# A change to a kernel

A Trainium2 kernel in raw Bass. Each change is traced through the code before it is run; then its result is given, and at the end why.

## The inputs

From the reference program:

~~~python
D_MODEL = 1024
BATCH = 1
SEQ = 1024
DEPTH = 2
N_A = DEPTH // 2
N_B = DEPTH - N_A
N_HEADS = 16
HEAD_DIM = D_MODEL // N_HEADS
CONV_WIDTH = 3
D_FF = ((8 * D_MODEL // 3 + 255) // 256) * 256
DILATED_GROUPS = ((128, 1), (512, 4), (2048, 16))
BLOCK = 128
EPS = 1e-6
kernel_name = "yoco_shortconv_dilated_alibi_trunk"
_drawn_inputs = setup_inputs
def setup_inputs(seed: int = 0) -> dict:
    key = jax.random.key(seed)
    ks = jax.random.split(key, 12)
    f32 = jnp.float32
    nrm = lambda k, shape, fan_in: jax.random.normal(k, shape, f32) * (fan_in ** -0.5)
    return {
        "x": jax.random.normal(ks[0], (BATCH, SEQ, D_MODEL), f32),
        "norm_g": 1.0 + 0.05 * jax.random.normal(ks[1], (DEPTH, 4, D_MODEL), f32),
        "conv_in_w": nrm(ks[2], (N_A, D_MODEL, 3 * D_MODEL), D_MODEL),
        "conv_w": nrm(ks[3], (N_A, CONV_WIDTH, D_MODEL), CONV_WIDTH),
        "conv_out_w": nrm(ks[4], (N_A, D_MODEL, D_MODEL), D_MODEL),
        "kv_norm_g": 1.0 + 0.05 * jax.random.normal(ks[5], (D_MODEL,), f32),
        "kv_w": nrm(ks[6], (D_MODEL, 2 * D_MODEL), D_MODEL),
        "q_w": nrm(ks[7], (N_B, D_MODEL, D_MODEL), D_MODEL),
        "o_w": nrm(ks[8], (N_B, D_MODEL, D_MODEL), D_MODEL),
        "ffn_in_w": nrm(ks[9], (DEPTH, D_MODEL, 2 * D_FF), D_MODEL),
        "ffn_out_w": nrm(ks[10], (DEPTH, D_FF, D_MODEL), D_FF),
    }
def setup_inputs(seed=0):
    import zlib
    import numpy as np
    out = dict(_drawn_inputs(seed))
    spreads = {}
    factors = {}
    for name, (base, spread) in spreads.items():
        noise = np.random.default_rng([zlib.crc32(name.encode()), seed]).standard_normal(out[name].shape)
        drawn = base * np.exp(spread * noise) if base else spread * noise
        out[name] = __import__('jax').numpy.asarray(drawn.astype(out[name].dtype))
    for name, factor in factors.items():
        out[name] = (out[name] * factor).astype(out[name].dtype)
    return out
~~~

## The kernel

This version passes the check below. Parts that the changes do not touch are left out, as marked.

~~~python
from contextlib import ExitStack
import numpy as np
import concourse.bass as bass
from concourse import mybir
F32 = mybir.dt.float32
F32R = mybir.dt.float32r
BF16 = mybir.dt.bfloat16
F16 = mybir.dt.float16
I32 = mybir.dt.int32
ALU = mybir.AluOpType
ACT = mybir.ActivationFunctionType
P = 128
HALF = 512
EPS = 1e-6
# ... lines 15 to 23 left out
        self.sem = sem
        self.start = {}
        total = CREDIT
        for ph in PHASES:
            self.start[ph] = total
            total += per_phase.get(ph, 0)
    def at(self, phase, count):
        return self.sem, count + self.start[phase]
def trunk(nc, x, norm_g, conv_in_w, conv_w, conv_out_w, kv_norm_g, kv_w, q_w, o_w,
          ffn_in_w, ffn_out_w, out):
    _, SEQ, D = x.shape
    TT = SEQ // P
    KT = D // P
    DFF = ffn_out_w.shape[1]
    FT = DFF // P
    GROUPS = FT // 2
    HD = 64
    PAIRS = D // P
    STEPS = 2 * TT
    CHUNK = KT * P
    assert SEQ == D == 1024 and FT % 2 == 0 and FT >= 4
    ffn_chunks = 3 * FT
    chunks = {"conv_in": 3 * KT, "conv_out": KT, "ffn0": ffn_chunks, "attn": 3 * PAIRS,
              "oproj": KT, "ffn1": ffn_chunks}
    chunk0 = {}
    total = 0
    for ph in PHASES:
        chunk0[ph] = total
        total += chunks.get(ph, 0)
    CHUNKS = total
    with ExitStack() as ctx:
        sem = lambda name: ctx.enter_context(nc.semaphore(name))
        def place(names):
            made = {}
            with ExitStack() as scope:
                for name, shape, dt in names:
                    made[name] = scope.enter_context(nc.sbuf_tensor(name, [P, *shape], dt))
            return made
        keep = lambda name, shape, dt=F32: ctx.enter_context(nc.sbuf_tensor(name, [P, *shape], dt))
        mix_conv = place([("mix_conv", [KT, SEQ], F32)])["mix_conv"]
        x_lo = keep("x_lo", [KT, SEQ], F32R)
        x_hi = keep("x_hi", [KT, SEQ], F32R)
        resid = keep("resid", [TT, D])
        raw = keep("raw", [RAW_RING, CHUNK])
# ... lines 68 to 79 stand in the diff
        rstd2 = keep("rstd2", [TT])
        slope = keep("slope", [2])
        neg_max = keep("neg_max", [2])
        den = keep("den", [2])
# ... lines 84 to 91 stand in the diff
        att = place([("pt_hi", [2, SEQ], F32R), ("pt_lo", [2, SEQ], F32R),
                     ("q_hi", [SEQ], F32R), ("q_lo", [SEQ], F32R),
# ... lines 94 to 98 left out
        junk, xn, g_post, g_pre, acc = (ffn[n] for n in ("junk", "xn", "g_post", "g_pre", "acc"))
        hid_hi, hid_lo, hid, silu_gate = (ffn[n] for n in ("hid_hi", "hid_lo", "hid", "silu_gate"))
        psum = ctx.enter_context(nc.psum_tensor("banks", [P, 8, HALF], F32))
        bank = lambda b: psum[:, b, :]
# ... lines 103 to 107 left out
        post_in, pre_in = sem("post_in"), sem("pre_in")
        held, held_sp = sem("held"), sem("held_sp")
        spilled, x_back, stored = sem("spilled"), sem("x_back"), sem("stored")
        def signal(name, **per_phase):
            return Signal(sem(name), per_phase)
        every_norm = {f"norm{i}": TT for i in range(5)}
        with_post = {f"norm{i}": TT for i in range(1, 5)}
        with_pre = {f"norm{i}": TT for i in range(4)}
        turned = {**with_pre, "oturn": TT}
        half_done = signal("half_done", conv_in=3 * KT, ffn0=2 * FT, ffn1=2 * FT, attn=3 * PAIRS)
        chunk_done = signal("chunk_done", **chunks)
        tok_done = signal("tok_done", conv_out=2 * (TT - 1), oproj=2 * (TT - 1),
                          ffn0=GROUPS * (2 * TT - 1), ffn1=GROUPS * (2 * TT - 1))
# ... lines 121 to 123 left out
        p_turned = signal("p_turned", attn=STEPS * PAIRS)
        pv_done = signal("pv_done", attn=STEPS * PAIRS)
# ... lines 126 to 132 stand in the diff
        silu_done = signal("silu_done", ffn0=2 * FT, ffn1=2 * FT)
        hh_done = signal("hh_done", ffn0=2 * FT, ffn1=2 * FT)
# ... lines 135 to 138 left out
        exp_done = signal("exp_done", attn=STEPS * PAIRS)
        ph_done = signal("ph_done", attn=STEPS * PAIRS)
# ... lines 141 to 151 stand in the diff
        hl_done = signal("hl_done", ffn0=2 * FT, ffn1=2 * FT)
        add_done = signal("add_done", ffn0=GROUPS * 2 * TT, ffn1=GROUPS * 2 * TT)
# ... lines 154 to 157 left out
        q_lo_done = signal("q_lo_done", attn=2 * PAIRS)
        vv_lo = signal("vv_lo", attn=2 * PAIRS)
# ... lines 160 to 169 stand in the diff
        acc_zero = signal("acc_zero", ffn0=1, ffn1=1)
        w_scaled = signal("w_scaled", attn=chunks["attn"] + 2)
        o_ready = signal("o_ready", attn=STEPS * PAIRS)
        def grant(eng, *signals):
            for s in signals:
# ... lines 175 to 188 stand in the diff
        RUN = 3
        PER_HALF = 3 * KT
# ... lines 191 to 195 left out
        SCORE, PROB, OUT, VTURN, PROJ = 0, 2, 4, 5, 6
        @block.sync
        def _(sp):
# ... lines 199 to 257 left out
            for t in range(TT):
                sp.wait_ge(*x_new.at("norm4", t + 1))
                sp.dma_start(out[0, t * P:(t + 1) * P, :], resid[:, t, :]).then_inc(stored, 16)
            sp.wait_ge(stored, 16 * TT)
        @block.tensor
        def _(pe):
            grant(pe, half_done, chunk_done, tok_done, xt_turned, v_turned, s_done, p_turned,
# ... lines 265 to 295 stand in the diff
                    last = q == KT // 2 - 1
# ... lines 297 to 304 stand in the diff
                            mm = pe.matmul(bank(t), a[:, 2 * q + k, t * P:(t + 1) * P],
                                           w[:, slot, k * HALF:(k + 1) * HALF],
                                           start=(q == 0 and i == 0),
                                           stop=(last and i == len(passes) - 1))
                        if t == TT - 1:
# ... lines 310 to 342 stand in the diff
                        t, h = o // 2, o % 2
                        pe.wait_ge(*add_done.at(ph, g * (2 * TT) + (o - 3)))
                        passes = [(a, w, j) for a, w in ((hid_hi, w_hi), (hid_hi, w_lo),
                                                        (hid_lo, w_hi)) for j in range(2)]
                        for i, (a, w, j) in enumerate(passes):
                            mm = pe.matmul(bank(4 + o % 4), a[:, j, t * P:(t + 1) * P],
                                           w[:, a_slot(n + j), h * HALF:(h + 1) * HALF],
                                           start=(i == 0), stop=(i == len(passes) - 1))
                        if o < 2 * TT - 1:
# ... lines 352 to 360 stand in the diff
                    in_product(base + 5, g * 6, 0, 1, tiles)
# ... lines 362 to 370 stand in the diff
                part, h = j // 2, j % 2
                c = 3 * fixed + part
                if i == 0:
                    if h == 0:
                        pe.wait_ge(*lo_ready.at("attn", moving * 3 + (c + 1)))
# ... lines 376 to 398 left out
            def attend(a, after):
# ... lines 400 to 428 left out
                def outputs(s):
# ... lines 430 to 433 left out
                    for n in range(2 * (i + 1)):
                        j = n % (i + 1)
                        p = att["pt_hi" if n <= i else "pt_lo"]
                        mm = pe.matmul(psum[:, OUT, 0:P], p[:, s % 2, j * P:(j + 1) * P],
# ... lines 438 to 443 stand in the diff
                    def fill(r0, r1):
# ... lines 445 to 453 left out
                        outputs(s - 1)
# ... lines 455 to 463 stand in the diff
            pe.wait_ge(*q_lo_done.at("attn", 1))
            for n, (q, k) in enumerate((("q_hi", "k_hi"), ("q_hi", "k_lo"), ("q_lo", "k_hi"))):
                mm = pe.matmul(psum[:, SCORE, 0:P], att[q][0:HD, 0:P], att[k][0:HD, 0, 0:P],
                               start=(n == 0), stop=(n == 2))
            mm.then_inc(s_done.sem, 1)
            with pe.Fori(0, PAIRS // 2 - 1) as g:
                for pp in range(2):
# ... lines 471 to 488 stand in the diff
                    return
                s = n % RAW_RING
                if chunk0["attn"] <= n < chunk0["oproj"] + 2:
                    act.wait_ge(w_scaled.sem, moving + (n - chunk0["attn"] + 1
# ... lines 493 to 499 left out
            def product(ph, h, a_count, n_count):
                if h == 0:
                    act.wait_ge(*half_done.at(ph, a_count))
                else:
                    act.wait_ge(*chunk_done.at(ph, n_count))
            def high_part(ph, t):
# ... lines 506 to 561 stand in the diff
            with act.Fori(0, KT // 2) as g:
                for pos in range(6):
                    f = pos // 3
                    prepare(pos + 2, g * 6)
                    for h in range(2):
                        if pos % 3 == 0:
                            product("conv_in", h, g * 6 + (pos + 1), g * 6 + (pos + 1))
                            act.wait_ge(*u_done.at("conv_in", g * 4 + (2 * f - 1 + h)))
                            act.copy(c_gate[:, h, :], bank(2 * (pos % 2) + h)) \
                                .then_inc(c_done.sem, 1)
                        elif pos % 3 == 2:
# ... lines 573 to 581 stand in the diff
                def silu(n, moving, j, tiles):
# ... lines 583 to 640 left out
            def attend(a, after):
# ... lines 642 to 659 left out
                for s in range(STEPS):
                    if s + 1 < STEPS or after:
                        exponentials(steps, s + 1)
                    probs_high(s)
# ... lines 664 to 669 stand in the diff
                            chunk(2 + c)
# ... lines 671 to 673 left out
                    for h in range(2):
# ... lines 675 to 680 stand in the diff
                act.wait_ge(*rden_done.at("attn", steps + (s - 1)))
                act.activation(att["scores"][:, s % 2, 0:n], att["scores"][:, s % 2, 0:n],
                               ACT.Exp, bias=neg_max[:, s % 2:s % 2 + 1], scale=-1.0,
                               accum_out=den[:, s % 2:s % 2 + 1]).then_inc(exp_done.sem, 1)
# ... lines 685 to 692 left out
            with act.Fori(0, PAIRS // 2 - 1) as g:
                for pp in range(2):
# ... lines 695 to 714 stand in the diff
            def prepare(n, moving=0):
                if n >= CHUNKS:
                    return
                dve.wait_ge(hi_ready.sem, moving + (n + 1 + CREDIT))
# ... lines 719 to 721 left out
            def product(ph, h, a_count, n_count):
                if h == 0:
                    dve.wait_ge(*half_done.at(ph, a_count))
                else:
                    dve.wait_ge(*chunk_done.at(ph, n_count))
            def low_part(ph, t):
                dve.wait_ge(*xh_ready.at(ph, t + 1))
                dve.tensor_tensor(tile_of(x_lo, t), by_tile(two_banks(turn_bank(ph, t))),
# ... lines 730 to 756 stand in the diff
                        if ph in pres:
                            ins = dve.scalar_tensor_tensor(out=xn[:, t % 2, :], in0=resid[:, t, :],
                                                           scalar=rstd2[:, t:t + 1], in1=g_pre[:],
                                                           op0=ALU.mult, op1=ALU.mult)
                        else:
# ... lines 762 to 772 stand in the diff
            dve.wait_ge(*xt_turned.at("norm0", TT))
            dve.memset(u[:, 0:2], 0.0).then_inc(table_step.sem, 1)
            dve.wait_ge(consts_in, 16 * 5)
            dve.wait_ge(*table_step.at("conv_in", 0))
# ... lines 777 to 816 left out
            def ffn_layer(ph):
                base = chunk0[ph]
                def hidden(n, moving, j, tiles):
                    for h in range(2):
# ... lines 821 to 823 left out
                        dve.tensor_tensor(hid[:, h, :], silu_gate[:, h, :], bank(2 + h),
                                          ALU.mult).then_inc(hid_done.sem, 1)
                def hidden_low(j, tiles):
                    for h in range(2):
                        cols = slice(h * HALF, (h + 1) * HALF)
                        dve.wait_ge(*hh_done.at(ph, tiles + (2 * j + 1 + h)))
# ... lines 830 to 846 stand in the diff
                    hidden(2 * j + 1, 0, j, 0)
                    hidden_low(j, 0)
                dve.wait_ge(*acc_zero.at(ph, 1))
                with dve.Fori(0, GROUPS - 1) as g:
                    tiles = g * 4 + 4
                    prepare(base + 6, g * 6)
# ... lines 853 to 859 stand in the diff
                    prepare(base + 11, g * 6)
# ... lines 861 to 867 stand in the diff
            def build_tables():
                rest, count = att["scores"][:, 0, :], att["scores"][:, 1, :]
                done = [1]
                def table(ins):
                    ins.then_inc(table_step.sem, 1)
# ... lines 873 to 942 left out
            def attend(a, after):
# ... lines 944 to 959 left out
                for s in range(STEPS):
# ... lines 961 to 965 left out
                        negated_scores(steps, s + 1)
# ... lines 967 to 972 stand in the diff
                            chunk(2 + c)
# ... lines 974 to 990 left out
            with dve.Fori(0, PAIRS // 2 - 1) as g:
                for pp in range(2):
# ... lines 993 to 999 stand in the diff
            ffn_layer("ffn1")
# ... lines 1001 to 1014 stand in the diff
                                     base=0, pattern=[[-1, P]], channel_multiplier=1))
            def inverse_root(sums, means, out_, t, before, mean_sig, rstd_sig, ph):
# ... lines 1017 to 1037 stand in the diff
            def scale_chunk(c, moving=0):
                n = chunk0["attn"] + c
# ... lines 1040 to 1064 left out
            def attend(a, after):
                moving, fixed = a
                for s in range(STEPS):
# ... lines 1068 to 1077 left out
                    pool.tensor_tensor(resid[:, i, bass.ds(moving * P + (fixed * P + e * HD), HD)],
                                       o[:, 0:HD], o[:, HD:P], ALU.add).then_inc(o_ready.sem, 1)
            for c in (2, 3, 4):
                scale_chunk(c)
            with pool.Fori(0, PAIRS // 2 - 1) as g:
                for pp in range(2):
# ... lines 1084 to 1089 stand in the diff
_INS = ("x", "norm_g", "conv_in_w", "conv_w", "conv_out_w", "kv_norm_g", "kv_w", "q_w", "o_w",
        "ffn_in_w", "ffn_out_w")
def kernel(**inputs):
# ... lines 1093 to 1096 left out
    for name in _INS:
        a = np.ascontiguousarray(inputs[name])
        arrays[f"in_{name}"] = a
        args.append(nc.dram_tensor(f"in_{name}", a.shape, mybir.dt.from_np(a.dtype),
                                   kind="ExternalInput").ap())
    shape = tuple(inputs["x"].shape)
# ... lines 1103 to 1106 left out
~~~

## The check

Each version is built for the chip and then run in the instruction-level simulator with its race detector on. The run must end, and the outputs must be finite and agree with the reference within bounds. A version can fail by a data race, a semaphore race, a deadlock, NaN or inf, wrong values, a read of memory that it has not written, or a refusal by the build. The simulator fills memory that was never written with NaN and refuses most reads of bytes that still belong to an earlier tile. The race detector takes semaphore waits and drains, with what follows from them, as order. Queue order serves between TensorE's matmuls and transposes, except in the row-tile case below; on another engine it does not order a compute instruction's write after an earlier compute instruction's read, whatever the distance. It also counts as data races, when nothing orders them, two engines on one PSUM bank and 32-partition quadrant, reads included; two matmuls from different row tiles of one tiling mode into one bank and quadrant; and two Pool instructions in which different Q7 cores both read or both write the same 16 partitions, the cores being counted from each operand's start partition. A wait on an engine's compute instruction covers its earlier compute instructions. Most reads of SBUF or PSUM bytes last written under another tensor's name are refused, padding included.

## Change 1, to the kernel above

~~~diff
--- before.py
+++ after.py
@@ -68,12 +68,13 @@
         w_hi = keep("w_hi", [SPLIT_RING, CHUNK], F32R)
         w_lo = keep("w_lo", [SPLIT_RING, CHUNK], F32R)
         ident = keep("ident", [P])
-        ones = keep("ones", [1])
         neg_half = keep("neg_half", [1])
         taps = keep("taps", [3, KT])
         gains = keep("gains", [3 * PAIRS + 2, KT])
+        square0 = keep("square0", [TT])
         square1 = keep("square1", [TT])
         square2 = keep("square2", [TT])
+        mean0 = keep("mean0", [TT])
         mean1 = keep("mean1", [TT])
         mean2 = keep("mean2", [TT])
         rstd1 = keep("rstd1", [TT])
@@ -84,8 +85,9 @@
         rden = keep("rden", [2])
         conv = place([("c_gate", [2, HALF], F32), ("u", [SEQ + 2], F32), ("y", [2, HALF], F32),
                       ("y_hi", [KT, SEQ], F32R), ("y_lo", [KT, SEQ], F32R)])
-        ffn = place([("junk", [D], BF16),
-                     ("xn", [2, D], F32), ("g_post", [D], F32), ("g_pre", [D], F32),
+        ffn = place([("g_post", [D], F32),
+                     ("junk", [D], BF16),
+                     ("xn", [2, D], F32), ("g_pre", [D], F32),
                      ("acc", [TT, D], F32), ("hid_hi", [2, SEQ], F32R), ("hid_lo", [2, SEQ], F32R),
                      ("hid", [2, HALF], F32), ("silu_gate", [2, HALF], F32)])
         dist_i = place([("dist_i", [SEQ], I32)])["dist_i"]
@@ -126,7 +128,7 @@
         hi_ready = signal("hi_ready", **chunks)
         c_done = signal("c_done", conv_in=2 * KT)
         yh_done = signal("yh_done", conv_in=2 * KT)
-        mix_done = signal("mix_done", conv_out=2 * TT, oproj=2 * TT)
+        sq0_done = signal("sq0_done", conv_out=TT, oproj=TT)
         sq1_done = signal("sq1_done", **with_post)
         sq2_done = signal("sq2_done", **with_pre)
         xh_ready = signal("xh_ready", **turned)
@@ -141,11 +143,11 @@
         o_done = signal("o_done", attn=STEPS * PAIRS)
         lo_ready = signal("lo_ready", **chunks)
         u_done = signal("u_done", conv_in=2 * KT)
+        mix_done = signal("mix_done", conv_out=2 * TT, oproj=2 * TT)
         tap_done = signal("tap_done", conv_in=6 * KT)
         ymul_done = signal("ymul_done", conv_in=2 * KT)
         yl_done = signal("yl_done", conv_in=2 * KT)
-        scaled = signal("scaled", **with_post)
-        x_new = signal("x_new", **with_post)
+        scaled = signal("scaled", norm2=TT, norm4=TT)
         xn_ready = signal("xn_ready", **with_pre)
         xl_ready = signal("xl_ready", **turned)
         hid_done = signal("hid_done", ffn0=2 * FT, ffn1=2 * FT)
@@ -160,10 +162,12 @@
         max_done = signal("max_done", attn=STEPS * PAIRS)
         pl_done = signal("pl_done", attn=STEPS * PAIRS)
         rden_done = signal("rden_done", attn=STEPS * PAIRS)
-        setup_step = signal("setup_step", norm0=4)
+        setup_step = signal("setup_step", norm0=3)
         gain_step = signal("gain_step", norm2=4)
         dist_ready = signal("dist_ready", attn=1)
+        mean0_done = signal("mean0_done", conv_out=TT, oproj=TT)
         mean1_done = signal("mean1_done", **with_post)
+        x_new = signal("x_new", **with_post)
         rstd1_done = signal("rstd1_done", **with_post)
         mean2_done = signal("mean2_done", **with_pre)
         rstd2_done = signal("rstd2_done", **with_pre)
@@ -175,14 +179,18 @@
                 eng.sem_inc(s.sem, CREDIT)
         tile_of = lambda a, t: a[:, :, t * P:(t + 1) * P]
         by_tile = lambda a: a.rearrange("p (k c) -> p k c", c=P)
-        def mixed(phase, t):
-            if phase == "norm1":
-                return tile_of(mix_conv, t)
-            return by_tile(acc[:, t, :])
         def row(g):
             return g.partition_broadcast(P)
         def turn_bank(ph, t):
-            return 2 * (t % 2) + (4 * (t // (TT // 2)) if ph not in ("norm2", "oturn") else 0)
+            if ph == "oturn":
+                return 4 if t == TT - 1 else 6
+            if ph == "norm2":
+                return 2 * (t % 2)
+            return 2 * (t % 2) + 4 * (t // (TT // 2))
+        LAG = {"norm0": (0, 0, 0, 2), "norm1": (1, 2, 3, 6), "norm2": (1, 2, 3, 5),
+               "norm3": (1, 2, 3, 6), "norm4": (1, 0, 0, 0)}
+        AFTER = {"norm1": "conv_out", "norm2": "ffn0", "norm3": "oproj", "norm4": "ffn1"}
+        OF_MIXER = ("norm1", "norm3")
         def a_slot(n):
             return n % SPLIT_RING
         block = ctx.enter_context(nc.Block())
@@ -265,31 +273,47 @@
                   pv_done)
             def weights(n, ph, moving=0):
                 pe.wait_ge(*lo_ready.at(ph, moving + n))
-            def feature_product(slot, banks, free, half_count, ph):
-                wk = lambda w, k: w[:, slot, k * P:(k + 1) * P]
+            def half_product(slot, out_bank, h, hook=None):
+                passes = [(w, a, k) for w, a in ((w_hi, x_hi), (w_hi, x_lo), (w_lo, x_hi))
+                          for k in range(KT)]
+                for i, (w, a, k) in enumerate(passes):
+                    mm = pe.matmul(bank(out_bank), w[:, slot, k * P:(k + 1) * P],
+                                   a[:, k, h * HALF:(h + 1) * HALF],
+                                   start=(i == 0), stop=(i == len(passes) - 1))
+                    if i == len(passes) - 1:
+                        mm.then_inc((chunk_done if h else half_done).sem, 1)
+                    if hook:
+                        hook()
+            def feature_product(slot, banks, free):
                 for h in range(2):
-                    if free is not None:
-                        free(h)
-                    passes = [(w, a, k) for w, a in ((w_hi, x_hi), (w_hi, x_lo), (w_lo, x_hi))
-                              for k in range(KT)]
-                    for i, (w, a, k) in enumerate(passes):
-                        mm = pe.matmul(bank(banks + h), wk(w, k), a[:, k, h * HALF:(h + 1) * HALF],
-                                       start=(i == 0), stop=(i == len(passes) - 1))
-                    mm.then_inc((chunk_done if h else half_done).sem, 1)
+                    free(h)
+                    half_product(slot, banks + h, h)
+            def opening(ph, norm_ph):
+                weights(2, ph)
+                pe.wait_ge(*xl_ready.at(norm_ph, TT // 2))
+                count = [0]
+                def turn_between():
+                    count[0] += 1
+                    if count[0] % (3 * KT * 2 // (TT // 2)) == 0:
+                        turn(norm_ph, TT // 2 - 1 + count[0] // (3 * KT * 2 // (TT // 2)))
+                for c in range(2):
+                    half_product(a_slot(chunk0[ph] + c), 2 * c, 0, turn_between)
+                pe.wait_ge(*xl_ready.at(norm_ph, TT))
+                for c in range(2):
+                    half_product(a_slot(chunk0[ph] + c), 2 * c + 1, 1)
             def turn_tile(ph, t, src):
-                pe.wait_ge(*xl_ready.at(ph, t - 1))
+                pe.wait_ge(*xl_ready.at(ph, t if ph == "oturn" else t - 1))
                 b = turn_bank(ph, t)
                 for k in range(KT):
                     mm = pe.transpose(psum[:, b + k // 4, (k % 4) * P:(k % 4 + 1) * P],
                                       src[:, k * P:(k + 1) * P], ident[:])
                 mm.then_inc(xt_turned.sem, 1)
-            def norm(ph):
-                for t in range(TT):
-                    pe.wait_ge(*xn_ready.at(ph, t + 1))
-                    if ph in ("norm1", "norm3"):
-                        pe.wait_ge(*mix_done.at({"norm1": "conv_out", "norm3": "oproj"}[ph],
-                                                TT + turn_bank(ph, t) + 2))
-                    turn_tile(ph, t, xn[:, t % 2, :])
+            def turn(ph, t):
+                pe.wait_ge(*xn_ready.at(ph, t + 1))
+                if ph in OF_MIXER:
+                    pe.wait_ge(*mix_done.at(AFTER[ph], TT + turn_bank(ph, t) + 2))
+                    pe.wait_ge(*sq1_done.at(ph, turn_bank(ph, t) + 2))
+                turn_tile(ph, t, xn[:, t % 2, :])
             def token_product(ph, a_hi, a_lo):
                 for c in range(KT):
                     half, q = c // (KT // 2), c % (KT // 2)
@@ -297,8 +321,11 @@
                     weights(c + 1, ph)
                     slot = a_slot(chunk0[ph] + c)
                     for t in range(TT):
+                        if ph == "oproj" and c == 0:
+                            pe.wait_ge(*xl_ready.at("oturn", t + 1 if t < TT // 2 else TT))
                         if half and q == 0:
                             pe.wait_ge(*mix_done.at(ph, t + 1))
+                            pe.wait_ge(*sq0_done.at(ph, t + 1))
                         passes = [(a, w, k) for a, w in ((a_hi, w_hi), (a_hi, w_lo), (a_lo, w_hi))
                                   for k in range(2)]
                         for i, (a, w, k) in enumerate(passes):
@@ -310,33 +337,38 @@
                             mm.then_inc(chunk_done.sem, 1)
                         elif last:
                             mm.then_inc(tok_done.sem, 1)
-            pe.wait_ge(*setup_step.at("norm0", 4))
-            norm("norm0")
-            pe.wait_ge(*xl_ready.at("norm0", TT))
-            with pe.Fori(0, KT // 2) as g:
+            pe.wait_ge(*setup_step.at("norm0", 3))
+            for t in range(TT // 2):
+                turn("norm0", t)
+            def conv_in_product(g, pos):
+                f = pos // 3
+                weights(pos + 1, "conv_in", g * 6)
+                def free(h):
+                    if pos % 3 == 0:
+                        pe.wait_ge(*u_done.at("conv_in", g * 4 + (2 * f - 1 + h)))
+                    elif pos % 3 == 1:
+                        pe.wait_ge(*ymul_done.at("conv_in", g * 4 + (2 * f - 1 + h)))
+                    else:
+                        pe.wait_ge(*c_done.at("conv_in", g * 4 + (2 * f + 1 + h)))
+                feature_product(a_slot(pos), 2 * (pos % 2), free)
+            opening("conv_in", "norm0")
+            for pos in range(2, 6):
+                conv_in_product(0, pos)
+            with pe.Fori(1, KT // 2) as g:
                 for pos in range(6):
-                    f = pos // 3
-                    weights(pos + 1, "conv_in", g * 6)
-                    def free(h, pos=pos, f=f):
-                        if pos % 3 == 0:
-                            pe.wait_ge(*u_done.at("conv_in", g * 4 + (2 * f - 1 + h)))
-                        elif pos % 3 == 1:
-                            pe.wait_ge(*ymul_done.at("conv_in", g * 4 + (2 * f - 1 + h)))
-                        else:
-                            pe.wait_ge(*c_done.at("conv_in", g * 4 + (2 * f + 1 + h)))
-                    feature_product(a_slot(pos), 2 * (pos % 2), free, None, "conv_in")
+                    conv_in_product(g, pos)
             pe.wait_ge(*yl_done.at("conv_in", 2 * KT))
             token_product("conv_out", y_hi, y_lo)
-            norm("norm1")
+            for t in range(TT // 2):
+                turn("norm1", t)
             def ffn_layer(ph, norm_ph):
                 base = chunk0[ph]
-                pe.wait_ge(*xl_ready.at(norm_ph, TT))
                 def in_product(n, moving, j, part, tiles):
                     weights(n - base + 1, ph, moving)
                     def free(h):
                         pe.wait_ge(*(hid_done if part else silu_done).at(ph, tiles + (2 * j - 1 + h)))
-                    feature_product(a_slot(n), 2 * part, free, None, ph)
-                def out_product(n, moving, g):
+                    feature_product(a_slot(n), 2 * part, free)
+                def out_product(n, moving, g, turning=False):
                     weights(n - base + 2, ph, moving)
                     pe.wait_ge(*hl_done.at(ph, g * 4 + 4))
                     for o in range(2 * TT):
@@ -352,9 +384,11 @@
                             mm.then_inc(tok_done.sem, 1)
                         else:
                             mm.then_inc(chunk_done.sem, 2)
-                for j in range(2):
-                    for part in range(2):
-                        in_product(base + 2 * j + part, 0, j, part, 0)
+                        if turning and h and t >= TT // 2:
+                            turn("norm2", t - TT // 2)
+                opening(ph, norm_ph)
+                for part in range(2):
+                    in_product(base + 2 + part, 0, 1, part, 0)
                 with pe.Fori(0, GROUPS - 1) as g:
                     tiles = g * 4 + 4
                     in_product(base + 4, g * 6, 0, 0, tiles)
@@ -362,9 +396,8 @@
                     out_product(base + 6, g * 6, g)
                     in_product(base + 8, g * 6, 1, 0, tiles)
                     in_product(base + 9, g * 6, 1, 1, tiles)
-                out_product(base + ffn_chunks - 2, 0, GROUPS - 1)
+                out_product(base + ffn_chunks - 2, 0, GROUPS - 1, turning=(ph == "ffn0"))
             ffn_layer("ffn0", "norm1")
-            norm("norm2")
             def project(r, i):
                 moving, fixed = r
                 j, i = i // PER_HALF, i % PER_HALF
@@ -438,6 +471,9 @@
                                        att["v_split"][:, parity, j, e, :],
                                        start=(n == 0), stop=(n == 2 * i + 1))
                     mm.then_inc(pv_done.sem, 1)
+                def turn_output(t):
+                    pe.wait_ge(*o_ready.at("attn", STEPS * PAIRS - TT + t + 1))
+                    turn_tile("oturn", t, resid[:, t, :])
                 for s in range(STEPS):
                     runs = slots[s] if after else 0
                     first = ends[s] - slots[s] * RUN
@@ -455,9 +491,18 @@
                     if after and s in (ends_in[2] + 2, ends_in[3] + 2):
                         turn_values(nxt, 0 if s == ends_in[2] + 2 else 1)
                     fill(min(2 * third, runs), runs)
+                    if not after and s >= TT + 2:
+                        turn_output(s - TT - 2)
                 outputs(STEPS - 1)
-            pe.wait_ge(*xl_ready.at("norm2", TT))
+                if not after:
+                    turn_output(TT - 2)
+                    turn_output(TT - 1)
+            pe.wait_ge(*xl_ready.at("norm2", TT // 2))
             for i in range(RUNS * RUN):
+                if i and i % (PER_HALF // 4) == 0 and i <= PER_HALF:
+                    turn("norm2", TT // 2 - 1 + i // (PER_HALF // 4))
+                if i == PER_HALF:
+                    pe.wait_ge(*xl_ready.at("norm2", TT))
                 if i in (3 * PER_HALF + KT, 4 * PER_HALF + KT):
                     turn_values((0, 0), i // PER_HALF - 3)
                 project((0, 0), i)
@@ -471,18 +516,13 @@
                     attend((g * 2, pp), True)
             attend((0, PAIRS - 2), True)
             attend((0, PAIRS - 1), False)
-            for t in range(TT):
-                pe.wait_ge(*o_ready.at("attn", STEPS * PAIRS - TT + t + 1))
-                if t == 0:
-                    pe.wait_ge(*pl_done.at("attn", STEPS * PAIRS))
-                turn_tile("oturn", t, resid[:, t, :])
-            pe.wait_ge(*xl_ready.at("oturn", TT))
             token_product("oproj", x_hi, x_lo)
-            norm("norm3")
+            for t in range(TT // 2):
+                turn("norm3", t)
             ffn_layer("ffn1", "norm3")
         @block.scalar
         def _(act):
-            grant(act, hi_ready, c_done, yh_done, mix_done, sq1_done, sq2_done, xh_ready,
+            grant(act, hi_ready, c_done, yh_done, sq0_done, sq1_done, sq2_done, xh_ready,
                   silu_done, hh_done, k_hi_done, q_hi_done, v_done, vv_hi, exp_done, ph_done, o_done)
             def prepare(n, moving=0):
                 if n >= CHUNKS:
@@ -506,56 +546,56 @@
                 act.wait_ge(*xt_turned.at(ph, t + 1))
                 act.copy(tile_of(x_hi, t), by_tile(two_banks(turn_bank(ph, t)))) \
                     .then_inc(xh_ready.sem, 1)
+            last_square = []
+            def square(src, sums, done, ph):
+                if last_square:
+                    act.wait_ge(*last_square[-1])
+                junk_out = junk[:, 0:src.shape[-1]] if len(src.shape) == 2 else by_tile(junk[:])
+                act.activation(junk_out, src, ACT.Square, accum_out=sums).then_inc(done.sem, 1)
             def norm(ph, late=CHUNKS):
                 post, pre = ph != "norm0", ph != "norm4"
-                for i in range(TT + 2):
+                _, lag2, _, lag_split = LAG[ph]
+                for i in range(TT + lag_split):
                     if i == TT:
                         prepare(late)
                     if post and i < TT:
-                        if ph in ("norm1", "norm3"):
-                            act.wait_ge(*mix_done.at({"norm1": "conv_out", "norm3": "oproj"}[ph],
-                                 TT + i + 1))
+                        if ph in OF_MIXER:
+                            if i < TT - 1:
+                                act.wait_ge(*tok_done.at(AFTER[ph], TT - 1 + i + 1))
+                            else:
+                                act.wait_ge(*chunk_done.at(AFTER[ph], KT))
+                            src = bank(i)
                         else:
-                            act.wait_ge(*add_done.at({"norm2": "ffn0", "norm4": "ffn1"}[ph],
-                                 (GROUPS - 1) * 2 * TT + 2 * i + 2))
-                        if pre and i >= 2:
-                            act.wait_ge(*sq2_done.at(ph, i - 1))
-                        elif i >= 1:
-                            act.wait_ge(*sq1_done.at(ph, i))
-                        act.activation(by_tile(junk[:]), mixed(ph, i), ACT.Square,
-                                       accum_out=square1[:, i:i + 1]).then_inc(sq1_done.sem, 1)
-                    t = i - 1 if post else i
+                            act.wait_ge(*add_done.at(AFTER[ph], (GROUPS - 1) * 2 * TT + 2 * i + 2))
+                            src = acc[:, i, :]
+                        square(src, square1[:, i:i + 1], sq1_done, ph)
+                        last_square.append(sq1_done.at(ph, i + 1))
+                    t = i - lag2
                     if pre and 0 <= t < TT:
                         if post:
                             act.wait_ge(*x_new.at(ph, t + 1))
                         else:
                             act.wait_ge(x_in[t], 16)
-                        if not post:
-                            act.wait_ge(*sq2_done.at(ph, t))
-                        elif i < TT:
-                            act.wait_ge(*sq1_done.at(ph, i + 1))
-                        else:
-                            act.wait_ge(*sq2_done.at(ph, t))
-                        act.activation(junk[:], resid[:, t, :], ACT.Square,
-                                       accum_out=square2[:, t:t + 1]).then_inc(sq2_done.sem, 1)
-                    if pre and i >= 2:
-                        high_part(ph, i - 2)
+                        square(resid[:, t, :], square2[:, t:t + 1], sq2_done, ph)
+                        last_square.append(sq2_done.at(ph, t + 1))
+                    if pre and i >= lag_split:
+                        high_part(ph, i - lag_split)
             def token_product(ph):
                 for c in range(KT):
                     prepare(chunk0[ph] + c + 2)
-                    half, q = c // (KT // 2), c % (KT // 2)
-                    if q < KT // 2 - 1:
+                    if c == KT // 2:
+                        act.wait_ge(*chunk_done.at(ph, c + 1))
+                        layer = 0 if ph == "conv_out" else 1
+                        act.dma_start(g_pre[:], row(norm_g[layer, 2])).then_inc(pre_in, 16)
+                    if c != KT // 2 - 1:
                         continue
                     for t in range(TT):
                         if t < TT - 1:
-                            act.wait_ge(*tok_done.at(ph, half * (TT - 1) + t + 1))
+                            act.wait_ge(*tok_done.at(ph, t + 1))
                         else:
                             act.wait_ge(*chunk_done.at(ph, c + 1))
-                        if ph == "conv_out":
-                            dst = mix_conv[:, 4 * half:4 * half + 4, t * P:(t + 1) * P]
-                        else:
-                            dst = by_tile(acc[:, t, half * HALF:(half + 1) * HALF])
-                        act.copy(dst, by_tile(bank(t))).then_inc(mix_done.sem, 1)
+                        square(bank(t), square0[:, t:t + 1], sq0_done, ph)
+                        last_square.append(sq0_done.at(ph, t + 1))
             prepare(0)
             prepare(1)
             norm("norm0")
@@ -573,9 +613,9 @@
                             act.wait_ge(*ymul_done.at("conv_in", g * 4 + (2 * f + 1 + h)))
                             act.copy(y_hi[:, g * 2 + f, h * HALF:(h + 1) * HALF], y[:, h, :]) \
                                 .then_inc(yh_done.sem, 1)
+            act.wait_ge(*u_done.at("conv_in", 2 * KT))
+            act.dma_start(g_post[:], row(norm_g[0, 1])).then_inc(post_in, 16)
             token_product("conv_out")
-            act.dma_start(g_post[:], row(norm_g[0, 1])).then_inc(post_in, 16)
-            act.dma_start(g_pre[:], row(norm_g[0, 2])).then_inc(pre_in, 16)
             norm("norm1")
             def ffn_layer(ph):
                 base = chunk0[ph]
@@ -664,6 +704,8 @@
                     if s >= 1:
                         outputs(s - 1)
                     if not after:
+                        if s >= TT + 3:
+                            high_part("oturn", s - TT - 3)
                         continue
                     for c, step in enumerate((1, ends_in[1] + 1, ends_in[3] + 1)):
                         if s == step:
@@ -675,6 +717,9 @@
                         if s == ends_in[2 + h] + 3:
                             values_high(nxt, h)
                 outputs(STEPS - 1)
+                if not after:
+                    for t in range(TT - 3, TT):
+                        high_part("oturn", t)
             def exponentials(steps, s):
                 n = (s % TT + 1) * P
                 act.wait_ge(*max_done.at("attn", steps + (s + 1)))
@@ -695,20 +740,17 @@
                     attend((g * 2, pp), True)
             attend((0, PAIRS - 2), True)
             attend((0, PAIRS - 1), False)
-            for t in range(TT):
-                high_part("oturn", t)
             act.wait_ge(*xl_ready.at("oturn", TT))
             act.wait_ge(spilled, 16)
             act.dma_start(resid[:], x_spill.rearrange("t p d -> p t d")).then_inc(x_back, 16)
             act.dma_start(g_post[:], row(norm_g[1, 1])).then_inc(post_in, 16)
-            act.dma_start(g_pre[:], row(norm_g[1, 2])).then_inc(pre_in, 16)
             token_product("oproj")
             norm("norm3")
             ffn_layer("ffn1")
             norm("norm4")
         @block.vector
         def _(dve):
-            grant(dve, lo_ready, u_done, tap_done, ymul_done, yl_done, scaled, x_new, xn_ready,
+            grant(dve, lo_ready, u_done, tap_done, ymul_done, yl_done, mix_done, scaled, xn_ready,
                   xl_ready, hid_done, hl_done, add_done, table_step, bias_ready, slope_ready,
                   k_lo_done, q_lo_done, vv_lo, max_done, pl_done, rden_done)
             f32 = lambda a: a.bitcast(F32)
@@ -730,27 +772,50 @@
                                   f32(tile_of(x_hi, t)), ALU.subtract).then_inc(xl_ready.sem, 1)
             posts = {"norm1": 1, "norm2": 2, "norm3": 3, "norm4": 4}
             pres = {"norm0": 1, "norm1": 2, "norm3": 3}
+            def take_output(ph, half, t):
+                if t < TT - 1:
+                    dve.wait_ge(*tok_done.at(ph, half * (TT - 1) + t + 1))
+                else:
+                    dve.wait_ge(*chunk_done.at(ph, (half + 1) * (KT // 2)))
+                if ph == "conv_out":
+                    dst = mix_conv[:, 4 * half:4 * half + 4, t * P:(t + 1) * P]
+                else:
+                    dst = by_tile(acc[:, t, half * HALF:(half + 1) * HALF])
+                dve.tensor_tensor(dst, by_tile(bank(t)),
+                                  by_tile(g_post[:, half * HALF:(half + 1) * HALF]),
+                                  ALU.mult).then_inc(mix_done.sem, 1)
+            def add_output(ph, o, chunks_done, g):
+                t, h = o // 2, o % 2
+                if o < 2 * TT - 1:
+                    dve.wait_ge(*tok_done.at(ph, g * (2 * TT - 1) + (o + 1)))
+                else:
+                    dve.wait_ge(*chunk_done.at(ph, chunks_done))
+                dve.wait_ge(*add_done.at(ph, g * (2 * TT) + (o - 2 * TT + 1)))
+                a = acc[:, t, h * HALF:(h + 1) * HALF]
+                dve.tensor_tensor(a, a, bank(4 + o % 4), ALU.add).then_inc(add_done.sem, 1)
             def norm(ph, late=CHUNKS):
                 post, pre = ph != "norm0", ph != "norm4"
+                lag1, _, lag_xn, lag_split = LAG[ph]
                 if post:
                     dve.wait_ge(post_in, 16 * posts[ph])
                 if ph in pres:
                     dve.wait_ge(pre_in, 16 * pres[ph])
-                if ph == "norm3":
-                    dve.wait_ge(x_back, 16)
-                for i in range(TT + 2):
+                for i in range(TT + max(lag1, lag_split)):
                     if i == TT:
                         prepare(late)
-                    if post and i < TT:
-                        m = mixed(ph, i)
-                        dve.wait_ge(*rstd1_done.at(ph, i + 1))
-                        dve.scalar_tensor_tensor(out=m, in0=m, scalar=rstd1[:, i:i + 1],
-                                                 in1=by_tile(g_post[:]), op0=ALU.mult,
+                    if ph in OF_MIXER and i < TT:
+                        take_output(AFTER[ph], 1, i)
+                    elif post and i < TT:
+                        for o in (2 * i, 2 * i + 1):
+                            add_output(AFTER[ph], o, ffn_chunks, GROUPS - 1)
+                    t = i - lag1
+                    if post and ph not in OF_MIXER and 0 <= t < TT:
+                        m = acc[:, t, :]
+                        dve.wait_ge(*rstd1_done.at(ph, t + 1))
+                        dve.scalar_tensor_tensor(out=m, in0=m, scalar=rstd1[:, t:t + 1],
+                                                 in1=g_post[:], op0=ALU.mult,
                                                  op1=ALU.mult).then_inc(scaled.sem, 1)
-                        dve.wait_ge(*scaled.at(ph, i + 1))
-                        dve.tensor_tensor(by_tile(resid[:, i, :]), by_tile(resid[:, i, :]), m,
-                                          ALU.add).then_inc(x_new.sem, 1)
-                    t = i - 1 if post else i
+                    t = i - lag_xn
                     if pre and 0 <= t < TT:
                         dve.wait_ge(*rstd2_done.at(ph, t + 1))
                         dve.wait_ge(*xt_turned.at(ph, t - 1))
@@ -762,11 +827,15 @@
                             ins = dve.tensor_scalar(xn[:, t % 2, :], resid[:, t, :],
                                                     rstd2[:, t:t + 1], None, ALU.mult)
                         ins.then_inc(xn_ready.sem, 1)
-                    if pre and i >= 2:
-                        low_part(ph, i - 2)
+                    if pre and i >= lag_split:
+                        low_part(ph, i - lag_split)
             def token_product(ph):
                 for c in range(KT):
                     prepare(chunk0[ph] + c + 2)
+                    if c == KT // 2 - 1:
+                        dve.wait_ge(post_in, 16 * (1 if ph == "conv_out" else 3))
+                        for t in range(TT):
+                            take_output(ph, 0, t)
             prepare(0)
             prepare(1)
             norm("norm0")
@@ -830,17 +899,6 @@
                         dve.tensor_tensor(hid_lo[:, j, cols], hid[:, h, :],
                                           f32(hid_hi[:, j, cols]), ALU.subtract) \
                            .then_inc(hl_done.sem, 1)
-                def accumulate(moving, g):
-                    for o in range(2 * TT):
-                        t, h = o // 2, o % 2
-                        if o < 2 * TT - 1:
-                            dve.wait_ge(*tok_done.at(ph, g * (2 * TT - 1) + (o + 1)))
-                        else:
-                            dve.wait_ge(*chunk_done.at(ph, moving))
-                        dve.wait_ge(*add_done.at(ph, g * (2 * TT) + (o - 2 * TT + 1)))
-                        a = acc[:, t, h * HALF:(h + 1) * HALF]
-                        dve.tensor_tensor(a, a, bank(4 + o % 4), ALU.add) \
-                           .then_inc(add_done.sem, 1)
                 for j in range(2):
                     prepare(base + 2 * j + 2)
                     prepare(base + 2 * j + 3)
@@ -853,7 +911,8 @@
                     prepare(base + 7, g * 6)
                     hidden(5, g * 6, 0, tiles)
                     prepare(base + 8, g * 6)
-                    accumulate(g * 6 + 8, g)
+                    for o in range(2 * TT):
+                        add_output(ph, o, g * 6 + 8, g)
                     prepare(base + 9, g * 6)
                     hidden_low(0, tiles)
                     prepare(base + 10, g * 6)
@@ -861,7 +920,6 @@
                     hidden(9, g * 6, 1, tiles)
                     hidden_low(1, tiles)
                 prepare(base + ffn_chunks)
-                accumulate(ffn_chunks, GROUPS - 1)
             ffn_layer("ffn0")
             norm("norm2", chunk0["attn"] + 1)
             dist, neg_log, bias = att["dist"][:], att["neg_log"][:], att["bias"][:]
@@ -967,6 +1025,8 @@
                     probs_low(s)
                     invert(s)
                     if not after:
+                        if s >= TT + 3:
+                            low_part("oturn", s - TT - 3)
                         continue
                     for c, step in enumerate((1, ends_in[1] + 1, ends_in[3] + 1)):
                         if s == step:
@@ -993,7 +1053,7 @@
                     attend((g * 2, pp), True)
             attend((0, PAIRS - 2), True)
             attend((0, PAIRS - 1), False)
-            for t in range(TT):
+            for t in range(TT - 3, TT):
                 low_part("oturn", t)
             token_product("oproj")
             norm("norm3")
@@ -1001,14 +1061,13 @@
             norm("norm4")
         @block.gpsimd
         def _(pool):
-            grant(pool, setup_step, gain_step, dist_ready, mean1_done, rstd1_done, mean2_done, rstd2_done, acc_zero,
-                  w_scaled, o_ready)
+            grant(pool, setup_step, gain_step, dist_ready, mean0_done, mean1_done, rstd1_done, x_new,
+                  mean2_done, rstd2_done, acc_zero, w_scaled, o_ready)
             step = [0]
             def setup(ins):
                 ins.then_inc(setup_step.sem, 1)
                 step[0] += 1
                 pool.wait_ge(*setup_step.at("norm0", step[0]))
-            setup(pool.memset(ones[:], 1.0))
             setup(pool.memset(neg_half[:], -0.5))
             setup(pool.memset(ident[:], 0.0))
             setup(pool.affine_select(out=ident[:], in_=ident[:], compare_op=ALU.not_equal, fill=1.0,
@@ -1017,21 +1076,56 @@
                 pool.wait_ge(*before.at(ph, t + 1))
                 pool.tensor_scalar(means[:, t:t + 1], sums[:, t:t + 1], 1.0 / D, EPS,
                                    ALU.mult, ALU.add).then_inc(mean_sig.sem, 1)
+                root(means, out_, t, mean_sig, rstd_sig, ph)
+            def root(means, out_, t, mean_sig, rstd_sig, ph):
                 pool.wait_ge(*mean_sig.at(ph, t + 1))
                 pool.tensor_tensor(out_[:, t:t + 1], means[:, t:t + 1], neg_half[:], ALU.pow) \
                     .then_inc(rstd_sig.sem, 1)
+            def first_means(ph):
+                for t in range(TT):
+                    pool.wait_ge(*sq0_done.at(ph, t + 1))
+                    pool.tensor_scalar(mean0[:, t:t + 1], square0[:, t:t + 1], 1.0 / D, EPS,
+                                       ALU.mult, ALU.add).then_inc(mean0_done.sem, 1)
             def norm(ph):
                 post, pre = ph != "norm0", ph != "norm4"
-                for i in range(TT + 1):
+                lag1, lag2, _, _ = LAG[ph]
+                if ph == "norm3":
+                    pool.wait_ge(x_back, 16)
+                for i in range(TT + max(lag1, lag2)):
                     if post and i < TT:
-                        inverse_root(square1, mean1, rstd1, i, sq1_done, mean1_done, rstd1_done, ph)
-                    t = i - 1 if post else i
+                        if ph in OF_MIXER:
+                            pool.wait_ge(*sq1_done.at(ph, i + 1))
+                            pool.wait_ge(*mean0_done.at(AFTER[ph], i + 1))
+                            pool.tensor_scalar(mean1[:, i:i + 1], square1[:, i:i + 1], 1.0 / D,
+                                               mean0[:, i:i + 1], ALU.mult, ALU.add) \
+                                .then_inc(mean1_done.sem, 1)
+                            root(mean1, rstd1, i, mean1_done, rstd1_done, ph)
+                        else:
+                            inverse_root(square1, mean1, rstd1, i, sq1_done, mean1_done,
+                                         rstd1_done, ph)
+                    t = i - lag1
+                    if post and 0 <= t < TT:
+                        x = resid[:, t, :]
+                        if ph in OF_MIXER:
+                            m = tile_of(mix_conv, t) if ph == "norm1" else by_tile(acc[:, t, :])
+                            pool.wait_ge(*mix_done.at(AFTER[ph], TT + t + 1))
+                            pool.wait_ge(*rstd1_done.at(ph, t + 1))
+                            ins = pool.scalar_tensor_tensor(out=by_tile(x), in0=m,
+                                                            scalar=rstd1[:, t:t + 1],
+                                                            in1=by_tile(x), op0=ALU.mult,
+                                                            op1=ALU.add)
+                        else:
+                            pool.wait_ge(*scaled.at(ph, t + 1))
+                            ins = pool.tensor_tensor(x, x, acc[:, t, :], ALU.add)
+                        ins.then_inc(x_new.sem, 1)
+                    t = i - lag2
                     if pre and 0 <= t < TT:
                         inverse_root(square2, mean2, rstd2, t, sq2_done, mean2_done, rstd2_done, ph)
             def zero_acc(ph, before, before_ph):
                 pool.wait_ge(*before.at(before_ph, TT))
                 pool.memset(acc[:], 0.0).then_inc(acc_zero.sem, 1)
             norm("norm0")
+            first_means("conv_out")
             norm("norm1")
             pool.wait_ge(*chunk_done.at("conv_out", KT))
             zero_acc("ffn0", x_new, "norm1")
@@ -1084,6 +1178,7 @@
                     attend((g * 2, pp), True)
             attend((0, PAIRS - 2), True)
             attend((0, PAIRS - 1), False)
+            first_means("oproj")
             norm("norm3")
             zero_acc("ffn1", x_new, "norm3")
             norm("norm4")
~~~

### Trace

1. Inventory of the diff, in order.
 - Tensors: `ones` goes; `square0` and `mean0` ([TT], 32 B) arrive.
 - `ffn` layout: `g_post` moves to the front, so it takes bytes 0–4095, `junk` 4096–6143, `xn` 6144–14335, `g_pre` 14336–18431.
 - Signals: `sq0_done` (ACT) and `mean0_done` (Pool) are new; `mix_done` moves from ACT to DVE and `x_new` from DVE to Pool; `scaled` shrinks to norm2 and norm4; `setup_step` goes from 4 to 3.
 - Helpers: `turn_bank` gives oturn banks 6/7 (4/5 for tile 7); `LAG`, `AFTER` and `OF_MIXER` are new.
 - PE: `half_product`, `opening` and `turn` interleave transposes with products; oturn moves into `attend`.
 - ACT: `square` now reads PSUM banks directly; for conv_out the `g_post` and `g_pre` DMAs move earlier.
 - DVE: `take_output` and `add_output`; the residual add leaves DVE.
 - Pool: `first_means`, `root`, and the residual add.

2. Layout. `c_gate` is 2·512·4 = 4096 B, exactly under `g_post`. The early DMA follows `act.wait_ge(*u_done.at("conv_in", 2 * KT))`, and pos 3's release by `u_done` shows that u is the reader of `c_gate` with the pos 1 bank. `g_pre` lies over `y_hi` tiles 0 and 1, which chunk 4 reads for the last time (q = 0, k = 0, 1); `chunk_done.at(ph, c + 1)` with c = 4 covers that. `junk` lies over `u`; conv_out starts on PE only after `yl_done` 16. These overlaps are ordered.

3. Opening for norm0. Turns 0–3 use banks 0–3, turns 4–7 use banks 4–7. `opening` waits for `xl_ready` 4, then chunk 0 writes bank 0 and chunk 1 bank 2, reading token columns 0–511. The hook fires every 3·8·2/4 = 12 matmuls, so counts 12, 24, 36, 48 give turns 4–7. Could it stall? DVE at i = 5 makes xn 5 after `xt_turned` 4, then low part 3, which frees PE. At i = 6, xn 6 needs turn 4, which needs xn 4 and `xl_ready` 3. It proceeds. `u`'s memset still waits for `xt_turned` 8, so `xn` is not overwritten early.

4. Norm arithmetic for the mixer. Mean0 = sq0/D + EPS, mean1 = sq1/D + mean0, so EPS enters once. `take_output` multiplies by gain first, Pool then does m·rstd1 + x. That is the same value. The `mix_conv` tile t shares bytes with `x_lo` tile t; `low_part(t)` comes after rstd2 of t, hence after Pool's read. In Pool's call, shapes are [P,8,128] on all three tensor operands.

5. The new readers of the token banks. For conv_out, first half, t = 0: PE ends bank 0 at c = 3 with `mm.then_inc(tok_done.sem, 1)`.
 - ACT, at c = 3: `act.wait_ge(*tok_done.at(ph, t + 1))`, then `square(bank(t), square0[:, t:t + 1], sq0_done, ph)`. It reads bank 0, all 128 partitions.
 - DVE, at c = 3: `dve.wait_ge(*tok_done.at(ph, half * (TT - 1) + t + 1))`, that is tok_done 1, then `tensor_tensor(dst, by_tile(bank(t)), ...)`. It also reads bank 0, all 128 partitions.
 Does anything order these two reads? `square` waits only on `last_square[-1]`, ACT's own earlier square. `take_output` waits only on tok_done or chunk_done, besides the single `post_in` wait ahead of the loop. DVE has no wait on `sq0_done`, and ACT has none on `mix_done`.

6. Could another chain order them by accident? The `post_in` wait reaches DVE from a DMA that ACT issues before its token_product, so it precedes the square and does not follow it. DVE's `prepare` waits for `hi_ready`; the ACT prepare for chunk c + 2 comes ahead of the square in the same trip, and later prepares come after it. DVE at c = 3 has waited only for chunk c + 2 = 5, issued by ACT before its squares. No edge runs from square 0 to take 0. In the other direction, ACT's `prepare` lines are partly unseen, but any DVE instruction that it can wait on by then comes before `take_output`. The two reads are unordered. Tile 7 is the same through chunk_done 4.

7. What that means. The PSUM page of the Trainium skill says ScalarE and VectorE reading one bank × quadrant at the same time raise `PSUM_COLLISION`, reads against reads included. The check states the same rule for its race detector. The former code had only ACT read these banks, with DVE working from the SBUF copy.

8. The second half repeats it: norm1's ACT loop waits for tok_done 7 + i + 1 and squares `bank(i)`, while DVE's `take_output(AFTER[ph], 1, i)` waits for that same count. PE's waits on `sq0_done`, `mix_done` and `sq1_done` protect PE's rewriting of the banks; they do not separate the two readers. The oproj path has the same pair.

9. Remaining places, briefly. norm2 turns 0–3 come after o = 9, 11, 13, 15 in banks 0–3, released by `hl_done`; xn 0 at DVE i = 3 needs adds only through 7, so no cycle. Turns 4–7 fall at i = 6, 12, 18, 24 of the projections, before the h = 1 half. oturn 0–6 use banks 6/7, each waiting for the previous low part; tile 7 waits for the last `o_ready` and for `xl_ready` 7, which comes after DVE's last probability reads. `high_part` followed by `low_part` is ordered by `xh_ready`, the very kind of edge that step 5 lacks. Grants follow the new owners. For Pool's `scalar_tensor_tensor`, the Trainium skill does not say whether the engine takes it; all its operands are in SBUF.

10. Weighing. Deadlock is not seen on the printed lines, and values would agree. The unordered ACT and DVE reads of one bank start at the first conv_out tile, follow the same increment, and hold on every schedule as a missing order. The forecast is a data race by PSUM bank conflict, met first in conv_out.

Verdict before the run: it fails with a data race (chance of passing: 5 in 100).

### Result

The version was refused by the build.

~~~text
ValueError: I-9710: Engine Pool is invalid for TensorScalarPtr instruction. Must be DVE. A scalar_tensor_tensor runs only on the Vector engine (DVE), and the compiler refuses the program. Use nc.vector.scalar_tensor_tensor
  line 1199, in kernel: trunk(nc, *args, result)
  line 1062, in trunk: @block.gpsimd
  line 1129, in _: norm("norm1")
  line 1113, in norm: ins = pool.scalar_tensor_tensor(out=by_tile(x), in0=m,
~~~

## Trying a fix

The message puts the refusal at line 1113, `ins = pool.scalar_tensor_tensor(out=by_tile(x), in0=m,`, reached through `norm("norm1")`: only DVE takes this form. Change 1 moved the residual update to Pool and fused the multiply by `rstd1` with the add. This is the only printed Pool use. Pool has to keep the update, as a scalar multiply in place in `m` and an add; the second reads the first's output, so a Pool signal orders them. The `mean1` line, traced just before, shows that Pool accepts a `tensor_scalar` with a per-partition scalar. Behind the refusal stand the unordered bank reads of steps 5 and 8. `take_output` serves both halves and both phases, so one wait there, on `sq0_done` or `sq1_done`, puts each DVE read after the ACT square.

~~~diff
--- before.py
+++ after.py
@@ -168,4 +168,5 @@
         mean0_done = signal("mean0_done", conv_out=TT, oproj=TT)
         mean1_done = signal("mean1_done", **with_post)
+        mix_scaled = signal("mix_scaled", norm1=TT, norm3=TT)
         x_new = signal("x_new", **with_post)
         rstd1_done = signal("rstd1_done", **with_post)
@@ -778,4 +779,8 @@
                 else:
                     dve.wait_ge(*chunk_done.at(ph, (half + 1) * (KT // 2)))
+                if half:
+                    dve.wait_ge(*sq1_done.at("norm1" if ph == "conv_out" else "norm3", t + 1))
+                else:
+                    dve.wait_ge(*sq0_done.at(ph, t + 1))
                 if ph == "conv_out":
                     dst = mix_conv[:, 4 * half:4 * half + 4, t * P:(t + 1) * P]
@@ -1063,4 +1068,5 @@
         def _(pool):
             grant(pool, setup_step, gain_step, dist_ready, mean0_done, mean1_done, rstd1_done, x_new,
+                  mix_scaled,
                   mean2_done, rstd2_done, acc_zero, w_scaled, o_ready)
             step = [0]
@@ -1111,8 +1117,8 @@
                             pool.wait_ge(*mix_done.at(AFTER[ph], TT + t + 1))
                             pool.wait_ge(*rstd1_done.at(ph, t + 1))
-                            ins = pool.scalar_tensor_tensor(out=by_tile(x), in0=m,
-                                                            scalar=rstd1[:, t:t + 1],
-                                                            in1=by_tile(x), op0=ALU.mult,
-                                                            op1=ALU.add)
+                            pool.tensor_scalar(m, m, rstd1[:, t:t + 1], None, ALU.mult) \
+                                .then_inc(mix_scaled.sem, 1)
+                            pool.wait_ge(*mix_scaled.at(ph, t + 1))
+                            ins = pool.tensor_tensor(by_tile(x), by_tile(x), m, ALU.add)
                         else:
                             pool.wait_ge(*scaled.at(ph, t + 1))
~~~

Both Pool instructions are of kinds already traced, and the wait between them closes their read after write. `x_new` still follows the last read of `m`, so `x_lo` is safe. The new DVE waits form no cycle: ACT's square of tile i needs `x_new` only through tile i - 3, and high part only through i - 7. One semaphore is added. What remains is a fault in the interleaved turns or in left-out lines that the refusal hid. Chance of passing: 66 in 100.

The patched version deadlocked.

~~~text
DeadlockException: Deadlock detected!
simulate(): machine quiescent with 47 timeline(s) still parked — deadlock:
  core 0 I-1589: parked on DeviceAcquire { device: Engine { engine: PE, component: WAIT_STAGE }, role: OTHER, parts: DeviceParts { mask: 65535, mode: 0 } }
  core 0 I-1589: parked on SemWait { wait: SyncWait { sync_type: semaphore, id: 150, ant_name: Some("xl_ready"), wait_mode: sem_ge_imm, wait_value: Some(28), wait_reg: None }, receive_overhead_ns: 29 }
  core 0 I-1590: parked on DeviceAcquire { device: Engine { engine: PE, component: WAIT_STAGE }, role: OTHER, parts: DeviceParts { mask: 65535, mode: 0 } }
  core 0 I-1591: parked on DeviceAcquire { device: Engine { engine: PE, component: WAIT_STAGE }, role: OTHER, parts: DeviceParts { mask: 65535, mode: 0 } }
[cut]
~~~

### A second try, on top of the first

The refusal is gone: the first cause held, and its patch built. A deadlock that it hid shows. I-1589 on PE waits for `xl_ready` at 28; `CREDIT` is left out, but with 16, 28 is norm1's count 4, likely the wait in `opening`. In norm1 `LAG` puts xn at tile i - 3 and the low part at i - 6. At i = 9 DVE must write xn 6 before `low_part(ph, 3)`, and xn 6 waits for `xt_turned` 5, which turn 4 gives. PE issues turn 4 only inside `opening`, after `xl_ready` 4, which is low part 3. That closes the cycle. Change 1's 6 sets it off; norm3 has the same 6. Norm0 and norm2 keep a distance of 2. Both split lags must be 5; opening earlier would free too few banks.

~~~diff
--- before.py
+++ after.py
@@ -189,6 +189,6 @@
                 return 2 * (t % 2)
             return 2 * (t % 2) + 4 * (t // (TT // 2))
-        LAG = {"norm0": (0, 0, 0, 2), "norm1": (1, 2, 3, 6), "norm2": (1, 2, 3, 5),
-               "norm3": (1, 2, 3, 6), "norm4": (1, 0, 0, 0)}
+        LAG = {"norm0": (0, 0, 0, 2), "norm1": (1, 2, 3, 5), "norm2": (1, 2, 3, 5),
+               "norm3": (1, 2, 3, 5), "norm4": (1, 0, 0, 0)}
         AFTER = {"norm1": "conv_out", "norm2": "ffn0", "norm3": "oproj", "norm4": "ffn1"}
         OF_MIXER = ("norm1", "norm3")
~~~

At i = 8 DVE writes xn 5, which needs only turn 3, then low part 3, so `opening` can start; xn 6 and xn 7 at i = 9 and 10 follow turns 4 and 5. High part t moves to i = t + 5, behind turn t, whose bank waits need no later ACT step, the latest being turn 1 on square 3. The left-out lines of the last `attend`, with the oturn turns, and races not yet reached are the risk. Chance of passing: 70 in 100.

The patched version passed the check.

The run confirms that the patch cures the fault; it was not run on a chip. The bank waits were never tested alone. The fused multiply is given up, and DVE reads a token bank only after the ACT square of that bank. "Pool has to keep the update" is too strong: the build's message itself offers `nc.vector.scalar_tensor_tensor`. "Both split lags must be 5" is too strong: at lag 6, low part 3 ahead of `xn` 6 also breaks the cycle. An earlier opening is barred not only by banks: its products read token columns 0 to 511, which include tile 3, so they need low part 3. "Latest being turn 1 on square 3" is false: turns 5 and 7 wait for square 7. `CREDIT` 16 was a guess.

## Why change 1 failed

The build's message gives the rule that decides the first fault: a `scalar_tensor_tensor` belongs to the Vector engine. Before the change the kernel's printed calls of it were on `dve`.

The deadlock, which the refusal hid, has its own rule: in an engine's program order, a producer may not stand behind a wait that needs its own product. Before the change PE turned all eight tiles of norm1 and norm3 in one loop, with no product between them, so turn 4 did not wait for low part 3.

On a chip. The build refuses this version, so no program exists and nothing reaches a chip.

The trace in hindsight. Step 9 went wrong. It reached the deciding line, left open whether the engine takes the instruction, and went on with "all its operands are in SBUF". Legal memory was taken for a legal engine. Step 4 likewise checked the values, the shapes and the order of the bytes of that call, but not its engine.

The diff showed a three-operand fused form appearing on `pool`, whose other printed arithmetic is `tensor_scalar`, `tensor_tensor`, `memset` and `affine_select`. Step 10 then left the open point out of its ranking, although a refusal precedes any race.

Steps 5 to 8 describe another fault: two engines read one bank after the same count, with no order between them on the printed lines. No run showed it, because the build stopped first and the first try already carried the waits for it.

Step 10 also wrote "Deadlock is not seen on the printed lines", and the second run refutes that. Step 3 traced the opening for norm0 alone, where the lags 0 and 2 put `xn` 5 and low part 3 in one DVE trip. Step 9 looked at norm2. Norm1 and norm3, with a distance of 3 between the two lags, were not traced. The patched version has a distance of 2 there.

To carry over. When a change moves arithmetic to another engine and fuses it, check that the new engine takes that instruction, as well as its operands' memory and shapes. A question of legality left open should be ranked ahead of any race, since the build refuses before anything runs. Where one schedule serves several phases with different lags, trace each set of lags for a cycle.
